# A change to a kernel

A Trainium2 kernel in raw Bass. Each change is traced through the code before it is run; then its result is given, and at the end why.

## The inputs

From the reference program:

~~~python
D_MODEL = 1024
BATCH = 1
SEQ = 128
DEPTH = 2
DEC_BATCH = 1
DEC_SEQ = 512
PAST_LEN = 128
GRID_W = 64
N_EVEN = (DEPTH + 1) // 2
N_ODD = DEPTH // 2
D_MIX = D_MODEL
D_A = D_MIX // 2
H_A = 4
DH_A = D_A // H_A
CHUNK = 128
D_RG = D_MIX // 2
H_RG = 8
BLK_RG = D_RG // H_RG
CONV_W = 4
RG_C = 8.0
HEAD_DIM = 64
N_HEADS = D_MIX // HEAD_DIM
N_KV = 4
GQA = N_HEADS // N_KV
WINDOW = 128
QBLK = 128
ROPE_BASE = 10000.0
D_FF = 4 * D_MODEL
N_MOD = 6
EPS = 1e-6
NEG_INF = -1e30
kernel_name = 'hybrid_dit_gmlp_rglru_swa_step'
~~~

The reference program's inputs, by name, type and shape:

~~~text
x_prompt: float32 [1, 128, 1024]
x_sample: float32 [1, 512, 1024]
c: float32 [1, 1024]
state_rglru: float32 [1, 1, 2, 512]
cache_k: float32 [1, 1, 128, 4, 64]
cache_v: float32 [1, 1, 128, 4, 64]
c_ctx: float32 [1024]
w_mod: float32 [2, 1024, 6144]
b_mod: float32 [2, 6144]
norm_mix_pre: float32 [2, 1024]
norm_mix_post: float32 [2, 1024]
norm_ffn_pre: float32 [2, 1024]
norm_ffn_post: float32 [2, 1024]
w_ffn_in: float32 [2, 1024, 4096]
w_ffn_out: float32 [2, 4096, 1024]
w_in_even: float32 [1, 1024, 2048]
w_out_even: float32 [1, 1024, 1024]
gmlp_norm: float32 [1, 512]
gmlp_ws: float32 [1, 4, 128, 128]
gmlp_bs: float32 [1, 4, 128]
rg_conv_w: float32 [1, 2, 4, 512]
rg_conv_b: float32 [1, 2, 512]
rg_wa: float32 [1, 2, 8, 64, 64]
rg_ba: float32 [1, 2, 512]
rg_wi: float32 [1, 2, 8, 64, 64]
rg_bi: float32 [1, 2, 512]
rg_lambda: float32 [1, 2, 512]
w_qkv: float32 [1, 1024, 1536]
w_out_odd: float32 [1, 1024, 1024]
attn_sink: float32 [1, 16]
~~~

## The kernel

This version passes the check below. Parts that the changes do not touch are left out, as marked.

~~~python
from contextlib import ExitStack
import numpy as np
import concourse.bass as bass
from concourse import mybir
P = 128
D = 1024
KD = D // P
TT = 5
TOK = TT * P
LAT = 4
FF = 4 * D
# ... lines 12 to 17 stand in the diff
EPS = 1e-6
G_MIX, G_FFN, CW, CB, BA, BI, LAM, ST, BS, NCOL = 0, 16, 32, 64, 72, 80, 88, 96, 104, 108
def schedule():
# ... lines 21 to 24 left out
        loads.append(dict(kind=kind, first=n["block"], blocks=blocks, m=n["m"], **spec))
        n["block"] += blocks
        return len(loads) - 1
    def step(kind, uses_a=0, uses_b=0, uses_m=0, frees=0, **spec):
        s = dict(kind=kind, a=n["a"], b=n["b"], m=n["m"], split=[], **spec)
        n["a"] += uses_a
        n["b"] += uses_b
        n["m"] += uses_m
        if frees:
            done = n.setdefault("freed", 0)
            s["split"] = list(range(done + RING, done + RING + frees))
            n["freed"] = done + frees
        s["frees"] = frees
        steps.append(s)
        return s
    pend = []
    def flush():
        if pend:
            layer, c, half, k = pend.pop()
            step("modfin", uses_m=1 if c not in (2, 5) else 2, layer=layer, c=c, half=half, n=k)
    cb = [0]
    def mod(layer, c, half):
# ... lines 47 to 52 left out
    def apair(what, tile, src, col, part=None, ld=None, norm=0):
# ... lines 54 to 57 left out
            return step("A", uses_a=0, what=what, tile=tile, j=j, parts=(0,), fin=False, norm=norm), ld
        return step("A", uses_a=2, frees=2, what=what, tile=tile, j=j, parts=(1,) if part == 1 else (0, 1), fin=True, norm=norm), ld
    def bgroup(what, nb, t, j, ph=None):
        step("B", uses_b=1, frees=4 if t == TT - 1 else 0, what=what, nb=nb, t=t, j=j, ph=ph)
    def bload(src, nb):
        ld = load("bcols", src=src, col=512 * nb, kh=0)
# ... lines 64 to 71 stand in the diff
    def ffn(layer, fillers):
        fill = list(fillers)
        ph = 1 if layer == 0 else 3
# ... lines 75 to 81 stand in the diff
        tiles(2)
        for c in range(FC):
            if c + 1 < FC:
# ... lines 85 to 106 left out
        for half in (0, 1):
# ... lines 108 to 119 left out
    step("root", tile=0)
# ... lines 121 to 129 left out
            step("root", tile=1)
# ... lines 131 to 133 left out
    for t in range(TT):
        bgroup("u", 0, t, j)
        if t == 0:
            step("root", tile=2)
            mod(0, 4, 0)
        if t == 2:
            mod(0, 4, 1)
# ... lines 141 to 149 stand in the diff
        for t in range(TT):
            bgroup("wout", nb, t, j, ph=1)
            if nb == 0 and t in (0, 2):
                mod(0, 2, t // 2)
            if nb == 0 and t == 4:
                flush()
# ... lines 156 to 162 stand in the diff
    for nb in (2, 0, 1):
        j = bload(("w_qkv",), nb)
        for t in range(TT):
            bgroup("qkv", nb, t, j)
            group = n["b"] - 1
            if nb == 2 and t < 2:
                T_(2, TT - 2 + t)
# ... lines 170 to 179 stand in the diff
        step(kind, n=i, g=units[i][0], t=units[i][1], **uses)
    unit("Q", 0, uses_m=1)
# ... lines 182 to 190 left out
    for nb in (0, 1):
        j = bload(("w_out_odd",), nb)
        for t in range(TT):
            bgroup("wout", nb, t, j, ph=3)
            if nb == 0 and t in (0, 2):
                mod(1, 2, t // 2)
            if nb == 0 and t == 4:
                flush()
# ... lines 199 to 205 stand in the diff
    pending = [(i, j) for i, s in enumerate(steps) for j in s["split"] if j < n["block"]]
    for s in steps:
# ... lines 208 to 223 left out
def hybrid_step(nc, A):
    f32, f32r, bf16 = mybir.dt.float32, mybir.dt.float32r, mybir.dt.bfloat16
    ALU, ACT, AX = mybir.AluOpType, mybir.ActivationFunctionType, mybir.AxisListType
    LOADS, STEPS = schedule()
    ctx = ExitStack()
    with ctx:
        def sb(name, shape, dt=f32):
            return ctx.enter_context(nc.sbuf_tensor(name, shape, dt))
# ... lines 232 to 234 left out
        def sem(name):
            return ctx.enter_context(nc.semaphore(name))
        X = sb("X", [P, TT, D])
        EARLY_H = alias("EARLY_H", [P, 4, 2048])
        HH = sb("HH", [P, KD, TOK], f32r)
        HL = sb("HL", [P, KD, TOK], f32r)
# ... lines 241 to 243 left out
        MX = alias("MX", [P, 2 * AS * TOK])
        AH = sb("AH", [P, AS, TOK], f32r)
        AL = sb("AL", [P, AS, TOK], f32r)
        ACC = sb("ACC", [P, TT, D])
        GG = sb("GG", [P, 4, D])
# ... lines 249 to 263 stand in the diff
        NCL = sb("NCL", [P, 8])
        NS = sb("NS", [P, 8])
        SV = sb("SV", [P, TT, 3])
        AST = sb("AST", [P, 2, 6, 4])
# ... lines 268 to 271 left out
        V = ACC[:, :, 512:1024]
        XR = MX[:, 0:2560].rearrange("p (j n) -> p j n", j=4)
        GT = MX[:, 2560:5120].rearrange("p (j n) -> p j n", j=4)
# ... lines 275 to 284 stand in the diff
        ROPE = GGF[:, 512:1024].rearrange("p (w t n) -> p w t n", w=2, t=LAT)
        KTOK = GGF[:, 1024:2048].rearrange("p (s n) -> p s n", s=4)
        Z = GGF.rearrange("p (u h n) -> p u h n", u=2, h=4)
        XCB = sb("XCB", [P, 2 * TOK])
        XC = [XCB[:, i * TOK:(i + 1) * TOK] for i in range(2)]
        JUNK = XCB[:, 0:D]
# ... lines 291 to 300 left out
        raw_in = [sem(f"raw_in{i}") for i in range(RAWN)]
        const_in = [sem(f"const_in{i}") for i in range(14)]
        w_hi, w_lo, mod_read = sem("w_hi"), sem("w_lo"), sem("mod_read")
        a_ready = [sem(f"a_ready{i}") for i in range(2)]
        a_free = [sem(f"a_free{i}") for i in range(2)]
        b_ready = [sem(f"b_ready{i}") for i in range(2)]
# ... lines 307 to 313 stand in the diff
        consts_made = sem("consts_made")
        ysum, xsum, x_new, xn_ready = sem("ysum"), sem("xsum"), sem("x_new"), sem("xn_ready")
# ... lines 316 to 322 stand in the diff
        l1_in = [sem(f"l1_in{i}") for i in range(4)]
        mod_done = sem("mod_done")
        k_out, k_hi, q_hi = sem("k_out"), sem("k_hi"), sem("q_hi")
        qk_ready, v_done = sem("qk_ready"), sem("v_done")
        s_done, z_ready, e_ready, p_ready, nm_ready, es_ready = (sem("s_done"), sem("z_ready"), sem("e_ready"),
                                                                 sem("p_ready"), sem("nm_ready"), sem("es_ready"))
        pt_mm = [sem(f"pt_mm{i}") for i in range(2)]
        pt_ready = sem("pt_ready")
        stored = sem("stored")
        def upto(eng, pair, n):
            eng.wait_ge(pair[n % 2], n // 2 + 1)
        def input_ready(eng, n):
            for half in (0, 1):
                eng.wait_ge(h_lo[half], n)
# ... lines 337 to 342 stand in the diff
            if s["kind"] == "A":
                upto(eng, a_ready, s["a"] + 1)
            elif s["kind"] == "B":
# ... lines 346 to 368 left out
        def dram_view(ld):
            k = ld["kind"]
            if k == "mod":
                w = A["w_mod"][ld["layer"]].rearrange("(p k) n -> p k n", k=KD)
                c0 = ld["c"] * D + ld["half"] * 512
                return w[:, 4 * ld["kh"]:4 * ld["kh"] + 4, c0:c0 + 512]
            if k == "w2":
                w = A["w_ffn_out"][ld["layer"]].rearrange("(k p) n -> p k n", p=P)
                k0 = 4 * ld["c"] + 2 * ld["kh"]
# ... lines 378 to 394 left out
        def m_bank(u):
            return PS[:, 6 + u % 2, :]
# ... lines 397 to 400 left out
        def _(sp):
# ... lines 402 to 417 left out
            for t in range(TT):
                sp.wait_ge(x_new, 3 * TT + t + 1)
                dst = A["y_prompt"][0] if t == 0 else A["y_sample"][0, (t - 1) * P:t * P, :]
# ... lines 421 to 424 left out
        def _(act):
            own = [0]
            def link(ins):
                own[0] += 1
# ... lines 429 to 435 stand in the diff
            act.dma_start(X[:, 1:TT, :], xs).then_inc(const_in[1], 16)
            act.dma_start(SEL[:, :, :], A["sel"]).then_inc(const_in[6], 16)
            act.dma_start(GMN, A["gmlp_norm"].broadcast_to([P, 512])).then_inc(const_in[8], 16)
            act.dma_start(SINK[:, :], A["attn_sink"].broadcast_to([P, 16])).then_inc(const_in[9], 16)
# ... lines 440 to 450 left out
            def split(s):
                for j, freed_by in s["split"]:
                    ld, b = BLOCK_LOAD[j]
# ... lines 454 to 469 stand in the diff
                                upto(act, m_ready, PV_M[i])
                        elif kind:
                            act.wait_ge(x_new, TT)
                        else:
                            act.wait_ge(rg_done, 4)
# ... lines 475 to 499 stand in the diff
                    layer, off = ph // 2, 0 if ph % 2 == 0 else 2
                    if n_:
                        act.wait_ge(h_lo[1], n_)
                    act.wait_ge(mod_done, 2 * ph + 2)
                    act.wait_ge(m_ready[u % 2], u // 2 + 1)
                    for i in range(4):
                        f = 4 + i
                        ins = nc.scalar.activation(HF[:, f, :], m_bank(u)[:, P * i:P * i + P], ACT.Identity,
                                                   scale=MODC[:, layer, off + 1, f, v:v + 1], bias=MODC[:, layer, off, f, v:v + 1])
                    ins.then_inc(m_free[u % 2], 1)
                    cols = slice(t * P, t * P + P)
                    act.wait_ge(m_free[(u - 1) % 2], (u - 1) // 2 + 1)
                    nc.scalar.copy(HH[:, 0:4, cols], HF[:, 0:4, :]).then_inc(h_hi, 1)
# ... lines 513 to 518 stand in the diff
                        if s["what"] == "xr":
                            nc.scalar.copy(XR[:, tile, :], a_bank(a)).then_inc(a_free[a % 2], 1)
                        elif s["what"] == "gate":
                            nc.scalar.activation(GT[:, tile, :], a_bank(a), ACT.Gelu_apprx_tanh).then_inc(a_free[a % 2], 1)
# ... lines 523 to 531 left out
                elif k == "rg":
# ... lines 533 to 535 left out
                    for d in (0, 1):
                        for w, dst, col in ((0, RR[d], BA), (1, II[d], BI)):
                            a = s["a"] + 2 * d + w
                            act.wait_ge(a_ready[a % 2], a // 2 + 1)
                            nc.scalar.activation(dst, a_bank(a), ACT.Sigmoid, bias=PC[:, col + 4 * d + j:col + 4 * d + j + 1])\
                                .then_inc(a_free[a % 2], 1)
                    act.wait_ge(a_free[0], (s["a"] + 3) // 2 + 1)
                    act.wait_ge(a_free[1], (s["a"] + 3) // 2 + 1)
# ... lines 544 to 554 stand in the diff
                    bank = PS[:, 4 + b % 2, :]
                    if s["what"] == "v":
                        act.wait_ge(b_ready[b % 2], b // 2 + 1)
                        nc.scalar.activation(V[:, s["t"], :], bank, ACT.Gelu_apprx_tanh).then_inc(b_free[b % 2], 1)
                        act.wait_ge(b_free[b % 2], b // 2 + 1)
                        link(nc.scalar.activation(U[:, s["t"], :], V[:, s["t"], :], ACT.Square, accum_out=SV[:, s["t"], 0:1]))
                    elif s["what"] == "u":
                        act.wait_ge(b_ready[b % 2], b // 2 + 1)
                        nc.scalar.activation(U[:, s["t"], :], bank, ACT.Gelu_apprx_tanh).then_inc(b_free[b % 2], 1)
# ... lines 564 to 591 stand in the diff
                    nc.scalar.copy(KH[:, :, c:c + P], m_bank(u).rearrange("p (g n) -> p g n", g=NKV)).then_inc(k_hi, 1)
                elif k == "Q":
                    u, i = s["m"], s["n"]
                    act.wait_ge(m_ready[u % 2], u // 2 + 1)
# ... lines 596 to 605 left out
                elif k == "softmax":
# ... lines 607 to 609 left out
                    for h in range(4):
                        nc.scalar.activation(Z[:, z, h, 0:nk], Z[:, z, h, 0:nk], ACT.Exp, scale=0.125,
                                             bias=AST[:, z, 1, h:h + 1], accum_out=AST[:, z, 2, h:h + 1]).then_inc(e_ready, 1)
# ... lines 613 to 645 left out
        def _(dve):
            own = [0]
            V_ = nc.vector
            def link(ins):
                own[0] += 1
                ins.then_inc(dve_done, 1)
                dve.wait_ge(dve_done, own[0])
# ... lines 653 to 658 left out
            def conv(j):
# ... lines 660 to 662 left out
                for d in (0, 1):
# ... lines 664 to 666 left out
                    for sh in (1, 2, 3):
                        for lo, hi in ((0, P), (P, TOK)):
                            dst, src = (slice(lo + sh, hi), slice(lo, hi - sh)) if d == 0 else (slice(lo, hi - sh), slice(lo + sh, hi))
                            ins = V_.scalar_tensor_tensor(XC[d][:, dst], XR[:, j, src], w(3 - sh if d == 0 else sh),
# ... lines 671 to 692 left out
            def remainder(i):
# ... lines 694 to 696 left out
                V_.tensor_tensor(HL[:, 2 * g:2 * g + 2, cols], m_bank(u)[:, 0:256].rearrange("p (k n) -> p k n", k=2),
                                 HH[:, 2 * g:2 * g + 2, cols].bitcast(f32), ALU.subtract).then_inc(m_free[u % 2], 1)
            nmod = nchain = nkt = nscale = 0
            fin_g = 0
            prev_t = None
            for s in STEPS:
                k = s["kind"]
# ... lines 704 to 709 stand in the diff
                    link(V_.tensor_scalar(LG[:, 1, :], lam, -1.0, None, ALU.mult))
                    V_.tensor_tensor(LG[:, 0, :], lam, LG[:, 1, :], ALU.min).then_inc(lam_e, 1)
                    dve.wait_ge(lam_e, 2)
                    e, v, w, acc = LG[:, 1, :], LG[:, 0, :], LG[:, 2, :], LG[:, 3, :]
# ... lines 714 to 718 left out
                    for q in (15, 13, 11, 9, 7, 5, 3, 1):
                        link(V_.tensor_tensor(acc, acc, w, ALU.mult))
                        link(V_.tensor_scalar(acc, acc, 1.0 / q, None, ALU.add))
# ... lines 722 to 736 stand in the diff
                        fin_g += half == 0
                        for v in (0, 1):
                            u = s["m"] + v
                            dve.wait_ge(m_ready[u % 2], u // 2 + 1)
                            dve.wait_ge(gg_in[half], 32 * fin_g)
                            g = GG[:, (0 if c == 2 else 2) + v, 512 * half:512 * half + 512]
                            V_.tensor_tensor(g, m_bank(u), g, ALU.mult).then_inc(m_free[u % 2], 1)
                    else:
                        u = s["m"]
                        dve.wait_ge(m_ready[u % 2], u // 2 + 1)
# ... lines 747 to 773 stand in the diff
                    v = 0 if t == 0 else 1
                    if s["n"]:
                        dve.wait_ge(h_lo[0], s["n"])
                    dve.wait_ge(m_ready[u0 % 2], u0 // 2 + 1)
# ... lines 778 to 784 left out
                elif k == "A":
                    if s["what"] == "xr" and s["fin"] and s["tile"] == 2:
                        conv(0)
                    if s["what"] == "ffn" and s["fin"]:
                        for tile in (s["tile"], s["tile"] + 1):
# ... lines 790 to 792 left out
                            if tile:
                                dve.wait_ge(a_hi, tile)
                                dve.wait_ge(a_lo, tile)
                            V_.tensor_tensor(XC[1], XC[0], XC[0], ALU.mult).then_inc(sq_ready, 1)
                            dve.wait_ge(a_hi, tile + 1)
# ... lines 798 to 810 stand in the diff
                elif k == "root":
# ... lines 812 to 817 stand in the diff
                    V_.tensor_tensor(GT[:, j, :], GT[:, j, :], TH[0], ALU.mult).then_inc(rg_done, 1)
                elif k == "B":
                    b, t, nb, what = s["b"], s["t"], s["nb"], s["what"]
# ... lines 821 to 824 left out
                elif k == "rope":
                    t, nb, b = s["t"], s["nb"], s["group"]
# ... lines 827 to 829 left out
                    dst = ACC[:, t, 512 * nb:512 * nb + 512] if nb < 2 else k_tok(t)
# ... lines 831 to 837 left out
                    else:
# ... lines 839 to 841 left out
                        parts = lambda x, o: x.rearrange("p (h b o f) -> p h b o f", b=2, o=2, f=16)[:, :, :, o, :]
                        link(V_.tensor_tensor(hv(dst), hv(bank), ROPE[:, 0, t - 1, :].unsqueeze(1).broadcast_to([P, heads, HD]), ALU.mult))
                        for o in (0, 1):
                            sn = parts(ROPE[:, 1, t - 1, :], o).broadcast_to([P, heads, 2, 16])
                            ins = V_.tensor_tensor(parts(QK2[:, 0:n], o), parts(bank[:, 0:n], 1 - o), sn, ALU.mult)
# ... lines 847 to 860 left out
                elif k == "G2":
                    t, c = s["t"], s["c"]
                    for nh in (0, 1):
                        b = s["b"] + nh
                        bank = PS[:, 4 + b % 2, :]
                        acc = ACC[:, t, 512 * nh:512 * nh + 512]
                        dve.wait_ge(b_ready[b % 2], b // 2 + 1)
                        if c:
# ... lines 869 to 875 stand in the diff
                    dve.wait_ge(vs_ready, 1)
                    dve.wait_ge(const_in[8], 16)
# ... lines 878 to 899 stand in the diff
                    m0 = mask_start(t)
                    if i == 0:
                        dve.wait_ge(k_out, 16)
                        dve.wait_ge(l1_in[0], 16)
                        dve.wait_ge(const_in[9], 16)
# ... lines 905 to 928 left out
        def _(pe):
            MM = nc.tensor.matmul
            TR = nc.tensor.transpose
# ... lines 932 to 936 left out
            def a_acquire(a):
                if a >= 2:
                    pe.wait_ge(a_free[a % 2], a // 2)
            def b_acquire(b):
                if b >= 2:
                    pe.wait_ge(b_free[b % 2], b // 2)
            def m_acquire(u):
# ... lines 944 to 957 stand in the diff
                    if s["n"] == 0:
                        pe.wait_ge(cl_ready, 1)
                    for kh in (0, 1):
# ... lines 961 to 965 left out
                                     start=(kh == 0), stop=(kh == 1))
                        if kh == 0:
# ... lines 968 to 981 stand in the diff
                        for i in range(4):
                            ins = TR(m_bank(u)[:, P * i:P * i + P], PART[:, P * i:P * i + P], IDN[:, :])
                        ins.then_inc(m_ready[u % 2], 1)
# ... lines 985 to 995 left out
                elif k == "A":
# ... lines 997 to 1002 left out
                    for i, part in order:
# ... lines 1004 to 1007 left out
                        c0, c1 = RANGE[part]
# ... lines 1009 to 1025 left out
                                ins = MM(a_bank(a)[:, c0:c1], BD[:, w, d, j, :], XC[d][:, c0:c1], start=True, stop=True)
                            ins.then_inc(a_ready[a % 2], 1)
                elif k == "B":
# ... lines 1029 to 1035 stand in the diff
                    elif what == "qkv":
                        input_ready(pe, 2 * TT + (t + 1 if nb == 2 else TT))
                    for kt in range(KD):
# ... lines 1039 to 1046 left out
                elif k == "G2":
# ... lines 1048 to 1051 left out
                    for nh in (0, 1):
                        b = s["b"] + nh
                        b_acquire(b)
                        for kt in range(4):
                            j, slot = s["j"] + kt, (32 * s["layer"] + 4 * s["c"] + kt) % AS
                            hs, cols = slice(t * P, t * P + P), slice(512 * nh, 512 * nh + 512)
# ... lines 1058 to 1071 stand in the diff
                        a_acquire(a)
                        for (c0, c1), (t0, t1) in zip(RANGE, ((0, 2), (2, TT))):
                            ins = MM(a_bank(a)[:, c0:c1], WST[:, h, :], V[:, t0:t1, P * h:P * h + P], start=True, stop=True)
# ... lines 1075 to 1086 left out
                elif k == "kT":
# ... lines 1088 to 1097 left out
                            ins = MM(m_bank(u)[half:half + 64, P * g:P * g + P], k_tok(t)[:, HD * g:HD * g + HD], IDN[:, :], start=True, stop=True)
                    ins.then_inc(m_ready[u % 2], 1)
                elif k == "Q":
# ... lines 1101 to 1108 stand in the diff
                        for half in (0, 64):
                            ins = MM(m_bank(u)[half:half + 64, P * h:P * h + P], ACC[:, t, c:c + HD], IDN[:, :], start=True, stop=True)
                    ins.then_inc(m_ready[u % 2], 1)
# ... lines 1112 to 1127 left out
                elif k == "PV":
                    i, g, t = s["n"], s["g"], s["t"]
                    keys = key_tiles(t)
                    base = pv_steps(i)
                    u = s["m"]
# ... lines 1133 to 1138 stand in the diff
                        q = base + kt
                        if q >= 2:
# ... lines 1141 to 1144 left out
                    def values(kt):
# ... lines 1146 to 1175 left out
    return dict(ident=np.eye(P, dtype=np.float32), sel=sel, mask=mask, rope=np.ascontiguousarray(rope))
def kernel(**inputs):
# ... lines 1178 to 1187 left out
    A = {n: nc.dram_tensor(f"in_{n}", a.shape, mybir.dt.from_np(a.dtype), kind="ExternalInput").ap() for n, a in arrays.items()}
    for n, shape in outs.items():
        A[n] = nc.dram_tensor(f"out_{n}", shape, mybir.dt.float32, kind="ExternalOutput").ap()
# ... lines 1191 to 1195 left out
~~~

## The check

Each version is built for the chip and then run in the instruction-level simulator with its race detector on. The run must end, and the outputs must be finite and agree with the reference within bounds. A version can fail by a data race, a semaphore race, a deadlock, NaN or inf, wrong values, a read of memory that it has not written, or a refusal by the build. The simulator fills memory that was never written with NaN and refuses most reads of bytes that still belong to an earlier tile.

## Change 1, to the kernel above

~~~diff
--- before.py
+++ after.py
@@ -12,6 +12,7 @@
 FC = FF // 512
 HD = 64
 NKV = 4
+N_MOD = 6
 RAWN = 2
 RING = 6
 AS = 6
@@ -64,8 +65,10 @@
         load("bcols", src=src, col=512 * nb, kh=1)
         return loads[ld]["first"]
     tcount = [0]
-    def P_(ph, t):
-        step("P", ph=ph, t=t, yb=n["b"] - 1)
+    def P_(ph, t, parts=("post", "pre")):
+        for part in parts:
+            if (part == "post" and ph) or (part == "pre" and ph < 4):
+                step(part, ph=ph, t=t, yb=n["b"] - 1)
     def T_(ph, t):
         step("T", uses_m=2, ph=ph, t=t, n=tcount[0])
         tcount[0] += 1
@@ -75,7 +78,6 @@
         def tiles(nt, part=None, ld=None):
             return apair("ffn", nt + 32 * layer, ("w1", layer), nt * P, part, ld, ph)[1]
         ld = tiles(0, 0)
-        T_(ph, TT - 2)
         mod(*fill.pop(0))
         T_(ph, TT - 1)
         tiles(0, 1, ld)
@@ -141,9 +143,9 @@
             step("rg", uses_a=4, tile=3)
         if t == 3:
             step("root", tile=3)
-    step("wsin")
+            step("vnorm", uses_m=1)
     flush()
-    step("gmlp", uses_a=4, uses_m=1)
+    step("gmlp", uses_a=4)
     step("ya", uses_m=TT)
     for nb in (0, 1):
         j = bload(("w_out_even",), nb)
@@ -156,7 +158,10 @@
             if nb:
                 if t > 1:
                     T_(1, t - 2)
-                P_(1, t)
+                P_(1, t, ("post",))
+                if t == TT - 1:
+                    T_(1, TT - 2)
+                P_(1, t, ("pre",))
     ffn(0, [(0, 5, 0), (0, 5, 1)] + [(1, c, h) for c in (0, 1, 3, 4) for h in (0, 1)])
     step("l1in")
     k_use = None
@@ -170,10 +175,11 @@
             if nb == 2 and t:
                 k_use = n["m"]
                 step("kT", uses_m=1, t=t - 1, group=group - 1)
+            if nb == 0 and t == 0:
+                step("kT", uses_m=1, t=TT - 1)
+                step("kT", uses_m=1, t=TT)
             step("rope", nb=nb, t=t, group=group, pu=k_use - 1 if nb == 2 and t > 2 else None)
         if nb == 2:
-            step("kT", uses_m=1, t=TT - 1)
-            step("kT", uses_m=1, t=TT)
             step("kvout", group=group - t)
     units = [(g, t) for t in range(TT) for g in range(NKV)]
     def unit(kind, i, **uses):
@@ -199,7 +205,10 @@
             if nb:
                 if t > 1:
                     T_(3, t - 2)
-                P_(3, t)
+                P_(3, t, ("post",))
+                if t == TT - 1:
+                    T_(3, TT - 2)
+                P_(3, t, ("pre",))
     ffn(1, [(1, 5, 0), (1, 5, 1)])
     mod_step = {ld: i for i, s in enumerate(steps) if s["kind"] == "mod" for ld in (s["ld"], s["ld"] + 1)}
     owner = [i for i, ld in enumerate(loads) for _ in range(ld["blocks"])]
@@ -249,15 +258,15 @@
         QS = alias("QS", [P, 2, 512], f32r)
         HF = sb("HF", [P, KD, P])
         PART = sb("PART", [P, 512])
-        BMR = sb("BMR", [2, 512])
+        BMR = sb("BMR", [1, 512])
         IDN = sb("IDN", [P, P])
         SEL = sb("SEL", [P, 2, P])
         CC = sb("CC", [P, 2, KD])
         CSG = sb("CSG", [P, 2, KD])
         CL = sb("CL", [P, KD, 32])
         MODC = sb("MODC", [P, 2, 4, KD, 2])
-        SHEET = sb("SHEET", [NCOL, P])
         PC = sb("PC", [P, NCOL])
+        BC = sb("BC", [P, 2, N_MOD * KD])
         STAT = sb("STAT", [P, TT, 6])
         EPSC = sb("EPSC", [P, 1])
         LG = sb("LG", [P, 4, 8])
@@ -275,10 +284,10 @@
         BD = MX[:, 5120:7168].rearrange("p (w d j n) -> p w d j n", w=2, d=2, j=4)
         GMN = MX[:, 7168:7680]
         GGF = GG[:, :, :].rearrange("p v n -> p (v n)")
-        RG = [GGF[:, i * TOK:(i + 1) * TOK] for i in range(6)] + [HF[:, :, :].rearrange("p k n -> p (k n)")[:, 0:TOK]]
-        RR, II, TH, DD = RG[0:2], RG[2:4], RG[4:6], RG[6]
-        WST = GG[:, 2, 0:512].rearrange("p (h n) -> p h n", h=4)
-        WSR = GG[:, 2, 512:1024].rearrange("p (h n) -> p h n", h=4)
+        RG = [GGF[:, i * TOK:(i + 1) * TOK] for i in range(6)]
+        RR, II, TH = RG[0:2], RG[2:4], RG[4:6]
+        WST, WSR = HF[:, 0:4, :], HF[:, 4:8, :]
+        SHEET, SHEET2 = HF[0:NCOL, 0, :], HF[0:2 * N_MOD * KD, 1, :]
         KH = AH[:, :, :].rearrange("p s n -> p (s n)")[:, 0:3072].rearrange("p (g n) -> p g n", g=NKV)
         KL = AL[:, :, :].rearrange("p s n -> p (s n)")[:, 0:3072].rearrange("p (g n) -> p g n", g=NKV)
         QK2 = GGF[:, 0:512]
@@ -307,7 +316,7 @@
         b_free = [sem(f"b_free{i}") for i in range(2)]
         m_ready = [sem(f"m_ready{i}") for i in range(2)]
         m_free = [sem(f"m_free{i}") for i in range(2)]
-        bmr_in, bmr_free = sem("bmr_in"), sem("bmr_free")
+        bmr_in = sem("bmr_in")
         gg_in = [sem(f"gg_in{i}") for i in range(2)]
         dve_done, act_done = sem("dve_done"), sem("act_done")
         cl_ready, lam_e, lam_ready, csg = sem("cl_ready"), sem("lam_e"), sem("lam_ready"), sem("csg")
@@ -316,7 +325,7 @@
         h_hi = sem("h_hi")
         h_lo = [sem(f"h_lo{i}") for i in range(2)]
         sq_ready, a_hi, a_lo = sem("sq_ready"), sem("a_hi"), sem("a_lo")
-        xc_ready, ea_ready, q_ready, root_ready, rg_done = (sem("xc_ready"), sem("ea_ready"), sem("q_ready"), sem("root_ready"),
+        xc_ready, ea_ready, t_ready, root_ready, rg_done = (sem("xc_ready"), sem("ea_ready"), sem("t_ready"), sem("root_ready"),
                                                             sem("rg_done"))
         vs_ready, vn_ready, wst_in = sem("vs_ready"), sem("vn_ready"), sem("wst_in")
         mix_hi, mix_lo = sem("mix_hi"), sem("mix_lo")
@@ -337,6 +346,10 @@
         CHUNK_B = [s["b"] + 1 for s in STEPS if s["kind"] == "G2" and s["t"] == TT - 1]
         PV_M = [s["m"] for s in STEPS if s["kind"] == "PV"]
         KT_M = [s["m"] for s in STEPS if s["kind"] == "kT"][-1]
+        GATE_M = [s["m"] for s in STEPS if s["kind"] == "modfin" and s["c"] in (2, 5)]
+        PART_M = [s["m"] + (s["c"] in (2, 5)) for s in STEPS if s["kind"] == "modfin"]
+        MOD_M = [s["m"] for s in STEPS if s["kind"] == "mod"]
+        YA_M = [s["m"] for s in STEPS if s["kind"] == "ya"][0]
         Q_M = [s["m"] for s in STEPS if s["kind"] == "Q"]
         QKV_B = [s["b"] for s in STEPS if s["kind"] == "B" and s["what"] == "qkv"][-1]
         def step_done(eng, s):
@@ -429,7 +442,8 @@
                 ins.then_inc(act_done, 1)
                 act.wait_ge(act_done, own[0])
             xs = A["x_sample"][0].rearrange("(t p) n -> p t n", p=P)
-            act.dma_start(SHEET[:, :], A["sheet"]).then_inc(const_in[2], 16)
+            act.dma_start(SHEET, A["sheet"]).then_inc(const_in[2], 16)
+            act.dma_start(SHEET2, A["b_mod"].rearrange("l (k n) -> (l k) n", n=P)).then_inc(const_in[10], 16)
             act.dma_start(IDN[:, :], A["ident"]).then_inc(const_in[5], 16)
             act.dma_start(CC[:, 0, :], A["c_ctx"].rearrange("(p k) -> p k", k=KD)).then_inc(const_in[3], 16)
             act.dma_start(CC[:, 1, :], A["c"][0].rearrange("(p k) -> p k", k=KD)).then_inc(const_in[4], 16)
@@ -454,16 +468,16 @@
                     raw_arrived(act, ld)
                     step_done(act, freed_by)
                     nc.scalar.copy(ring_view(WH, ld, j), w_view(ld, b)).then_inc(w_hi, 1)
-            cnt = dict(nx=0)
+            ngate = 0
             for s in STEPS:
                 k = s["kind"]
                 if k == "mod":
-                    if s["n"]:
-                        act.wait_ge(bmr_free, s["n"])
-                    c0 = s["c"] * D + 512 * s["half"]
-                    act.dma_start(BMR[:, :], A["b_mod"][s["layer"]:s["layer"] + 1, c0:c0 + 512].broadcast_to([2, 512]))\
-                        .then_inc(bmr_in, 16)
                     if s["c"] in (2, 5):
+                        if ngate:
+                            upto(act, m_ready, GATE_M[ngate - 1] + 1)
+                        ngate += 1
+                        c0 = s["c"] * D + 512 * s["half"]
+                        act.dma_start(BMR[:, :], A["b_mod"][s["layer"]:s["layer"] + 1, c0:c0 + 512]).then_inc(bmr_in, 16)
                         half, kind = s["half"], 0 if s["c"] == 2 else 2
                         if s["layer"] == 1:
                             for i in (18, 19):
@@ -475,25 +489,25 @@
                         g = A["norm_mix_post" if kind == 0 else "norm_ffn_post"][s["layer"]:s["layer"] + 1, 512 * half:512 * half + 512]
                         for v in (0, 1):
                             act.dma_start(GG[:, kind + v, 512 * half:512 * half + 512], g.broadcast_to([P, 512])).then_inc(gg_in[half], 16)
-                if k == "P":
+                if k == "post":
+                    ph, t = s["ph"], s["t"]
+                    b = s["yb"]
+                    act.wait_ge(b_free[b % 2], b // 2 + 1)
+                    if ph % 2 == 0:
+                        act.wait_ge(a_lo, 16 * ph)
+                    link(nc.scalar.activation(JUNK, ACC[:, t, :], ACT.Square, accum_out=STAT[:, t, 0:1]))
+                    nc.scalar.activation(STAT[:, t, 1:2], STAT[:, t, 0:1], ACT.Sqrt, scale=1.0 / D, bias=EPSC[:, :])\
+                        .then_inc(ysum, 1)
+                elif k == "pre":
                     ph, t = s["ph"], s["t"]
                     if ph:
-                        b = s["yb"]
-                        act.wait_ge(b_free[b % 2], b // 2 + 1)
-                        if ph % 2 == 0:
-                            act.wait_ge(a_lo, 16 * ph)
-                        link(nc.scalar.activation(JUNK, ACC[:, t, :], ACT.Square, accum_out=STAT[:, t, 0:1]))
-                        nc.scalar.activation(STAT[:, t, 1:2], STAT[:, t, 0:1], ACT.Sqrt, scale=1.0 / D, bias=EPSC[:, :])\
-                            .then_inc(ysum, 1)
-                        act.wait_ge(x_new, cnt["nx"] + 1)
-                        cnt["nx"] += 1
+                        act.wait_ge(x_new, (ph - 1) * TT + t + 1)
                     else:
                         act.wait_ge(const_in[0] if t == 0 else const_in[1], 16)
                         act.wait_ge(consts_made, 3)
-                    if ph < 4:
-                        link(nc.scalar.activation(JUNK, X[:, t, :], ACT.Square, accum_out=STAT[:, t, 3:4]))
-                        nc.scalar.activation(STAT[:, t, 4:5], STAT[:, t, 3:4], ACT.Sqrt, scale=1.0 / D, bias=EPSC[:, :])\
-                            .then_inc(xsum, 1)
+                    link(nc.scalar.activation(JUNK, X[:, t, :], ACT.Square, accum_out=STAT[:, t, 3:4]))
+                    nc.scalar.activation(STAT[:, t, 4:5], STAT[:, t, 3:4], ACT.Sqrt, scale=1.0 / D, bias=EPSC[:, :])\
+                        .then_inc(xsum, 1)
                 elif k == "T":
                     ph, t, n_ = s["ph"], s["t"], s["n"]
                     u, v = s["m"] + 1, min(s["t"], 1)
@@ -513,6 +527,9 @@
                     act.wait_ge(m_free[u % 2], u // 2 + 1)
                     nc.scalar.copy(HH[:, 4:8, cols], HF[:, 4:8, :]).then_inc(h_hi, 1)
                 elif k == "A" and s["fin"]:
+                    if s["what"] == "xr" and s["tile"] == 2:
+                        input_ready(act, TT)
+                        act.dma_start(WSR, A["gmlp_ws"][0].rearrange("h p q -> p h q")).then_inc(wst_in, 16)
                     for i in (0, 1):
                         a, tile = s["a"] + i, s["tile"] + i
                         act.wait_ge(a_ready[a % 2], a // 2 + 1)
@@ -544,11 +561,10 @@
                     act.wait_ge(lam_ready, 1)
                     for d in (0, 1):
                         c = 4 * d + j
-                        link(nc.scalar.activation(TH[d], RR[d], ACT.Tanh, scale=NCL[:, c:c + 1]))
+                        nc.scalar.activation(TH[d], RR[d], ACT.Tanh, scale=NCL[:, c:c + 1]).then_inc(t_ready, 1)
+                        act.wait_ge(t_ready, 2 * j + d + 1)
                         nc.scalar.activation(RR[d], RR[d], ACT.Exp, scale=LG[:, 3, c:c + 1]).then_inc(ea_ready, 1)
-                elif k == "root":
                     for d in (0, 1):
-                        act.wait_ge(q_ready, 2 * s["tile"] + d + 1)
                         nc.scalar.activation(TH[d], TH[d], ACT.Sqrt).then_inc(root_ready, 1)
                 elif k == "B":
                     b = s["b"]
@@ -564,28 +580,27 @@
                     elif s["what"] == "qkv" and s["nb"] == 2:
                         act.wait_ge(b_ready[b % 2], b // 2 + 1)
                         nc.scalar.copy(vv(s["t"]), PS[:, 4 + b % 2, 256:512]).then_inc(v_done, 1)
-                elif k == "wsin":
-                    act.wait_ge(rg_done, 4)
-                    act.dma_start(WSR, A["gmlp_ws"][0].rearrange("h p q -> p h q")).then_inc(wst_in, 16)
-                    with nc.allow_non_contiguous_dma(reason="1024 state values, features on the partitions"):
-                        act.dma_start(A["new_state"], NS[:, :]).then_inc(stored, 16)
                 elif k == "l1in":
                     upto(act, b_ready, CHUNK_B[FC - 1])
                     act.dma_start(MASK, A["mask"]).then_inc(l1_in[0], 16)
                     act.dma_start(ROPE, A["rope"].rearrange("p (w t n) -> p w t n", w=2, t=LAT)).then_inc(l1_in[1], 16)
                     act.dma_start(k_tok(TT), A["cache_k"][0, 0].rearrange("p g d -> p (g d)")).then_inc(l1_in[2], 16)
                     act.dma_start(vv(TT), A["cache_v"][0, 0].rearrange("p g d -> p (g d)")).then_inc(l1_in[3], 16)
-                elif k == "gmlp":
+                elif k == "vnorm":
                     act.wait_ge(act_done, own[0])
                     nc.scalar.activation(SV[:, :, 1:2], SV[:, :, 0:1], ACT.Sqrt, scale=1.0 / 512, bias=EPSC[:, :]).then_inc(vs_ready, 1)
+                elif k == "gmlp":
+                    act.wait_ge(rg_done, 4)
+                    with nc.allow_non_contiguous_dma(reason="1024 state values, features on the partitions"):
+                        act.dma_start(A["new_state"], NS[:, :]).then_inc(stored, 16)
+                    upto(act, b_ready, s["b"] - 1)
+                    for j in range(4):
+                        nc.scalar.copy(HH[:, 4 + j, :], GT[:, j, :]).then_inc(mix_hi, 1)
                 elif k == "ya":
                     for t in range(TT):
                         u = s["m"] + t
                         act.wait_ge(m_ready[u % 2], u // 2 + 1)
                         nc.scalar.copy(HH[:, 0:4, t * P:t * P + P], m_bank(u).rearrange("p (k n) -> p k n", k=4)).then_inc(mix_hi, 1)
-                    act.wait_ge(rg_done, 4)
-                    for j in range(4):
-                        nc.scalar.copy(HH[:, 4 + j, :], GT[:, j, :]).then_inc(mix_hi, 1)
                 elif k == "kT":
                     u, c = s["m"], P * key_slot(s["t"])
                     act.wait_ge(m_ready[u % 2], u // 2 + 1)
@@ -704,6 +719,7 @@
                 if k == "sheet":
                     u = s["m"]
                     dve.wait_ge(m_ready[u % 2], u // 2 + 1)
+                    V_.tensor_copy(BC[:, :, :].rearrange("p l k -> p (l k)"), m_bank(u)[:, P:P + 2 * N_MOD * KD])
                     V_.tensor_copy(PC[:, :], m_bank(u)[:, 0:NCOL]).then_inc(m_free[u % 2], 1)
                     dve.wait_ge(m_free[u % 2], u // 2 + 1)
                     lam = PC[:, LAM:LAM + 8]
@@ -722,15 +738,13 @@
                     link(V_.tensor_tensor(acc, acc, v, ALU.mult))
                     link(V_.tensor_scalar(v, lam, 0.0, 8.0, ALU.min, ALU.mult))
                     link(V_.scalar_tensor_tensor(acc, acc, -16.0, v, ALU.mult, ALU.add))
-                    V_.tensor_scalar(NCL[:, :], acc, -1.0, None, ALU.mult).then_inc(lam_ready, 1)
+                    V_.tensor_scalar(NCL[:, :], acc, -0.5, None, ALU.mult).then_inc(lam_ready, 1)
                 elif k == "mod":
                     u = s["m"]
-                    nmod += 1
-                    dve.wait_ge(bmr_in, 16 * nmod)
                     dve.wait_ge(m_ready[u % 2], u // 2 + 1)
+                    if s["n"]:
+                        upto(dve, m_ready, PART_M[s["n"] - 1])
                     V_.tensor_copy(PART[:, :], m_bank(u)).then_inc(m_free[u % 2], 1)
-                    dve.wait_ge(m_free[u % 2], u // 2 + 1)
-                    V_.tensor_tensor(PART[0:2, :], PART[0:2, :], BMR[:, :], ALU.add).then_inc(bmr_free, 1)
                 elif k == "modfin":
                     layer, c, half = s["layer"], s["c"], s["half"]
                     if c in (2, 5):
@@ -747,27 +761,30 @@
                         src = m_bank(u).rearrange("p (i g w) -> p i w g", i=4, g=4)[:, :, 0:2, :]
                         dst = modc(layer, c)[:, 4 * half:4 * half + 4, :]
                         V_.tensor_reduce(dst, src, AX.X, ALU.add).then_inc(m_free[u % 2], 1)
+                        dve.wait_ge(m_free[u % 2], u // 2 + 1)
+                        k0 = KD * c + 4 * half
+                        bias = BC[:, layer, k0:k0 + 4].unsqueeze(2).broadcast_to([P, 4, 2])
+                        link(V_.tensor_tensor(dst, dst, bias, ALU.add))
                         if c in (1, 4):
-                            dve.wait_ge(m_free[u % 2], u // 2 + 1)
                             g0 = (G_MIX if c == 1 else G_FFN) + 8 * layer + 4 * half
                             V_.scalar_tensor_tensor(dst[:, :, 0], dst[:, :, 0], 1.0, PC[:, g0:g0 + 4], ALU.add, ALU.mult)
                             V_.scalar_tensor_tensor(dst[:, :, 1], dst[:, :, 1], 1.0, PC[:, g0:g0 + 4], ALU.add, ALU.mult)\
                                 .then_inc(mod_done, 1)
                             nscale += 1
                             dve.wait_ge(mod_done, nscale)
-                elif k == "P":
+                elif k == "post":
                     ph, t = s["ph"], s["t"]
-                    if ph:
-                        nchain += 1
-                        dve.wait_ge(ysum, nchain)
-                        link(V_.reciprocal(STAT[:, t, 2:3], STAT[:, t, 1:2]))
-                        gain = GG[:, (0 if ph in (1, 3) else 2) + (t > 0), :]
-                        link(V_.scalar_tensor_tensor(ACC[:, t, :], ACC[:, t, :], STAT[:, t, 2:3], gain, ALU.mult, ALU.mult))
-                        V_.tensor_tensor(X[:, t, :], X[:, t, :], ACC[:, t, :], ALU.add).then_inc(x_new, 1)
-                    if ph < 4:
-                        dve.wait_ge(xsum, ph * TT + t + 1)
-                        link(V_.reciprocal(STAT[:, t, 5:6], STAT[:, t, 4:5]))
-                        V_.tensor_scalar(ACC[:, t, :], X[:, t, :], STAT[:, t, 5:6], None, ALU.mult).then_inc(xn_ready, 1)
+                    nchain += 1
+                    dve.wait_ge(ysum, nchain)
+                    link(V_.reciprocal(STAT[:, t, 2:3], STAT[:, t, 1:2]))
+                    gain = GG[:, (0 if ph in (1, 3) else 2) + (t > 0), :]
+                    link(V_.scalar_tensor_tensor(ACC[:, t, :], ACC[:, t, :], STAT[:, t, 2:3], gain, ALU.mult, ALU.mult))
+                    V_.tensor_tensor(X[:, t, :], X[:, t, :], ACC[:, t, :], ALU.add).then_inc(x_new, 1)
+                elif k == "pre":
+                    ph, t = s["ph"], s["t"]
+                    dve.wait_ge(xsum, ph * TT + t + 1)
+                    link(V_.reciprocal(STAT[:, t, 5:6], STAT[:, t, 4:5]))
+                    V_.tensor_scalar(ACC[:, t, :], X[:, t, :], STAT[:, t, 5:6], None, ALU.mult).then_inc(xn_ready, 1)
                 elif k == "T":
                     ph, t, u0 = s["ph"], s["t"], s["m"]
                     layer, off = ph // 2, 0 if ph % 2 == 0 else 2
@@ -798,13 +815,9 @@
                             V_.tensor_tensor(AL[:, slot, :], XC[1], AH[:, slot, :].bitcast(f32), ALU.subtract).then_inc(a_lo, 1)
                 elif k == "rg":
                     j = s["tile"]
-                    if j == 0:
-                        input_ready(dve, TT)
                     for d in (0, 1):
-                        dve.wait_ge(ea_ready, 2 * j + d + 1)
-                        link(V_.tensor_tensor(DD, RR[d], RR[d], ALU.mult))
-                        V_.scalar_tensor_tensor(TH[d], DD, 1.0, TH[d], ALU.add, ALU.mult).then_inc(q_ready, 1)
-                        dve.wait_ge(q_ready, 2 * j + d + 1)
+                        a = s["a"] + 2 * d + 1
+                        upto(dve, a_free, a)
                         link(V_.tensor_tensor(II[d], II[d], XC[d], ALU.mult))
                     if j < 3:
                         conv(j + 1)
@@ -812,6 +825,7 @@
                     j = s["tile"]
                     for d in (0, 1):
                         dve.wait_ge(root_ready, 2 * j + d + 1)
+                        link(V_.scalar_tensor_tensor(TH[d], RR[d], 1.0, TH[d], ALU.add, ALU.mult))
                         link(V_.tensor_tensor(II[d], II[d], TH[d], ALU.mult))
                         scans(d, j)
                     link(V_.tensor_tensor(TH[0], TH[0], TH[1], ALU.add))
@@ -869,7 +883,7 @@
                             V_.tensor_tensor(acc, acc, bank, ALU.add).then_inc(b_free[b % 2], 1)
                         else:
                             V_.tensor_copy(acc, bank).then_inc(b_free[b % 2], 1)
-                elif k == "gmlp":
+                elif k == "vnorm":
                     u = s["m"]
                     dve.wait_ge(m_ready[u % 2], u // 2 + 1)
                     V_.tensor_copy(WST, m_bank(u).rearrange("p (h n) -> p h n", h=4)).then_inc(m_free[u % 2], 1)
@@ -878,22 +892,22 @@
                     link(V_.reciprocal(SV[:, :, 2:3], SV[:, :, 1:2]))
                     for t in range(TT):
                         V_.scalar_tensor_tensor(V[:, t, :], V[:, t, :], SV[:, t, 2:3], GMN, ALU.mult, ALU.mult).then_inc(vn_ready, 1)
+                elif k == "gmlp":
                     for h in range(4):
                         a = s["a"] + h
                         dve.wait_ge(a_ready[a % 2], a // 2 + 1)
                         uh = U[:, :, P * h:P * h + P]
                         V_.scalar_tensor_tensor(uh, a_bank(a).rearrange("p (t n) -> p t n", t=TT), PC[:, BS + h:BS + h + 1], uh,
                                                 ALU.add, ALU.mult).then_inc(a_free[a % 2], 1)
+                        dve.wait_ge(mix_hi, h + 1)
+                        V_.tensor_tensor(HL[:, 4 + h, :], GT[:, h, :], HH[:, 4 + h, :].bitcast(f32), ALU.subtract).then_inc(mix_lo, 1)
                 elif k == "ya":
                     for t in range(TT):
                         u = s["m"] + t
-                        dve.wait_ge(mix_hi, t + 1)
+                        dve.wait_ge(mix_hi, 4 + t + 1)
                         cols = slice(t * P, t * P + P)
                         V_.tensor_tensor(HL[:, 0:4, cols], m_bank(u).rearrange("p (k n) -> p k n", k=4),
                                          HH[:, 0:4, cols].bitcast(f32), ALU.subtract).then_inc(m_free[u % 2], 1)
-                    for j in range(4):
-                        dve.wait_ge(mix_hi, TT + j + 1)
-                        V_.tensor_tensor(HL[:, 4 + j, :], GT[:, j, :], HH[:, 4 + j, :].bitcast(f32), ALU.subtract).then_inc(mix_lo, 1)
                 elif k == "softmax":
                     i, t, z = s["n"], s["t"], s["n"] % 2
                     nk = P * len(key_tiles(t))
@@ -944,14 +958,17 @@
                 if u >= 2:
                     pe.wait_ge(m_free[u % 2], u // 2)
             RANGE = ((0, 256), (256, TOK))
-            ntiles = 0
+            ntiles = ngate = 0
             pe.wait_ge(const_in[5], 16)
             for s in STEPS:
                 k = s["kind"]
                 if k == "sheet":
                     pe.wait_ge(const_in[2], 16)
                     u = s["m"]
-                    TR(m_bank(u)[:, 0:NCOL], SHEET[:, :], IDN[0:NCOL, 0:NCOL]).then_inc(m_ready[u % 2], 1)
+                    pe.wait_ge(const_in[10], 16)
+                    TR(m_bank(u)[:, 0:NCOL], SHEET, IDN[0:NCOL, 0:NCOL])
+                    nb = 2 * N_MOD * KD
+                    TR(m_bank(u)[:, P:P + nb], SHEET2, IDN[0:nb, 0:nb]).then_inc(m_ready[u % 2], 1)
                 elif k == "mod":
                     u = s["m"]
                     m_acquire(u)
@@ -968,14 +985,17 @@
                             ins.then_inc(mod_read, 1)
                     ins.then_inc(m_ready[u % 2], 1)
                 elif k == "modfin":
-                    pe.wait_ge(bmr_free, s["n"] + 1)
+                    upto(pe, m_free, MOD_M[s["n"]])
                     if s["c"] in (2, 5):
+                        ngate += 1
+                        pe.wait_ge(bmr_in, 16 * ngate)
                         if s["c"] == 2 and s["layer"] == 0 and s["half"] == 0:
                             pe.wait_ge(const_in[6], 16)
                         for v in (0, 1):
                             u = s["m"] + v
                             m_acquire(u)
-                            MM(m_bank(u), SEL[:, v, :], PART[:, :], start=True, stop=True).then_inc(m_ready[u % 2], 1)
+                            MM(m_bank(u), SEL[:, v, :], PART[:, :], start=True, stop=False)
+                            MM(m_bank(u), SEL[0:1, 0, :], BMR[:, :], start=False, stop=True).then_inc(m_ready[u % 2], 1)
                     else:
                         u = s["m"]
                         m_acquire(u)
@@ -1029,7 +1049,9 @@
                     b, t, nb, what = s["b"], s["t"], s["nb"], s["what"]
                     b_acquire(b)
                     if what == "wout":
-                        pe.wait_ge(mix_lo, 4)
+                        if s["ph"] == 1 and nb == 0:
+                            pe.wait_ge(mix_lo, 4)
+                            upto(pe, m_free, YA_M + t)
                         if s["ph"] == 3:
                             upto(pe, m_free, PV_M[-2])
                             upto(pe, m_free, PV_M[-1])
@@ -1058,14 +1080,16 @@
                             ins = split3(PS[:, 4 + b % 2, :], (AH[:, slot, hs], AL[:, slot, hs]),
                                          (WH[:, j % RING, cols], WL[:, j % RING, cols]), kt == 0, kt == 3)
                         ins.then_inc(b_ready[b % 2], 1)
-                elif k == "gmlp":
+                elif k == "vnorm":
                     u = s["m"]
                     m_acquire(u)
                     pe.wait_ge(wst_in, 16)
                     for h in range(4):
                         ins = TR(m_bank(u)[:, P * h:P * h + P], WSR[:, h, :], IDN[:, :])
                     ins.then_inc(m_ready[u % 2], 1)
-                    pe.wait_ge(m_free[u % 2], u // 2 + 1)
+                    vnorm_m = u
+                elif k == "gmlp":
+                    upto(pe, m_free, vnorm_m)
                     pe.wait_ge(vn_ready, TT)
                     for h in range(4):
                         a = s["a"] + h
@@ -1101,8 +1125,8 @@
                     u, g, t = s["m"], s["g"], s["t"]
                     m_acquire(u)
                     if s["n"] == 0:
-                        upto(pe, b_free, QKV_B - 1)
-                        upto(pe, b_free, QKV_B)
+                        upto(pe, b_free, QKV_B - LAT)
+                    if s["n"] == NKV:
                         pe.wait_ge(qk_ready, 3 * LAT)
                     for h in range(4):
                         c = HD * (4 * g + h)
@@ -1133,6 +1157,8 @@
                     m_acquire(u)
                     pe.wait_ge(p_ready, 4 * (i + 1))
                     if i == 0:
+                        upto(pe, b_free, QKV_B - 1)
+                        upto(pe, b_free, QKV_B)
                         pe.wait_ge(v_done, TT)
                         pe.wait_ge(l1_in[3], 16)
                     def transposed(kt):
~~~

### Trace

1. Hunks in order.
 - `N_MOD`; `P_` split into `post`/`pre`; `T_(ph, TT-2)` moved from `ffn` to before the last `pre`.
 - `wsin` dropped; `vnorm` (one m bank) placed after `root` 3, at u tile t=3; `gmlp` keeps four a banks.
 - kT 4 and kT 5 moved behind qkv group nb=0, t=0.
 - `BMR` becomes [1,512]; `BC` [P,2,48] added; `SHEET`, `SHEET2`, `WST`, `WSR` aliased on `HF`; `DD` removed.
 - `bmr_free` and `q_ready` removed, `t_ready` added; `GATE_M`, `PART_M`, `MOD_M`, `YA_M` added.
 - ACT: BMR load for gates only, WSR load at xr tile 2, tanh/exp/sqrt all in `rg`, GT copied to HH in `gmlp`.
 - DVE: BC copy, NCL factor -0.5, bias add in `modfin`, new `rg`/`root`, HL from GT in `gmlp`.
 - PE: two sheet transposes, two-matmul gate, `wout` waits per tile, Q waits reduced, b-bank waits moved to PV 0.

2. SHEET2. `b_mod` gives 2*48=96 rows of 128, which fit `HF[0:96, 1, :]`. The transpose goes to columns 128..223 of the bank and PC to 0..107, which are disjoint. PE waits for const_in[2] and const_in[10]. Column l*48+8c+4half+i holds feature 1024c+512half+128i+p, which is what `k0 = KD * c + 4 * half` selects. The old bias entered PART rows 0 and 1, one group of four; the reduce over g added it once. The new add after the reduce does so once as well. `m_free` orders reduce before add, and `link` orders add before scale. Closed.

3. Gate bias. `SEL[0:1, 0, :]` is used for both v. The reduce view `(i g w)` with w 0:2 puts vector v at row 32g+v, so row 0 of the selector for v=0 should be all ones. The construction of `sel` is left out, but the old sum over PART rows requires it. K=1 against BMR [1,512] writes 512 fp32, one bank. `start=True` then `start=False` on the same columns accumulates, as the Trainium skill states in its PSUM page.

4. BMR and PART reuse. ACT waits for m_ready of the previous gate's second bank, `GATE_M[ngate-1] + 1`, before the next DMA; PE waits for bmr_in 16, 32, and so on. Could DVE wait in `mod` n for `PART_M[n-1]` while that modfin stands later? The old code had no other guard on PART, so modfin n-1 must precede mod n in the list; otherwise PART would have been overwritten. No cycle follows. PE's `upto(pe, m_free, MOD_M[n])` waits for the PART copy.

5. RG arithmetic. With y=-log a, old: sqrt(tanh(y)(1+a²)) = sqrt(1-a²). New: NCL is half, TH=sqrt(tanh(y/2)). Since 1-a=tanh(y/2)(1+a), sqrt(1-a²)=TH(1+a), which is `(RR + 1.0) * TH`. The values agree.

6. RG ordering. ACT: tanh increments t_ready, 2j+d+1 is awaited, exp follows, then sqrt with root_ready. DVE root waits root_ready 2j+d+1; exp stands ahead on ACT's strict FIFO. For II, DVE waits for a_free of a=s.a+1 and s.a+3, the II sigmoids. The last also implies that PE has read XC before `conv(j + 1)`. The guard of ACT against overwriting RR while root j runs lies in left-out lines 533-535. `scans` is left out too.

7. HF as WSR/WST. The load waits `input_ready(act, TT)`, so five tiles are through both halves and HF is idle. PE transposes HF[4:8] into the m bank, and DVE copies it to HF[0:4]. The next HF writer is T(1,0); by then DVE has passed all a_ready of gmlp, so the WST reads are over. DD no longer writes HF. Closed.

8. HH/HL in `gmlp`. ACT waits for rg_done 4 and b_ready of group s.b-1, which is u tile 4, the last reader of HH. DVE writes HL[4+h] after a_ready of a later PE instruction. mix_hi runs 1..4 here, then 5..9 in `ya`, matching `4 + t + 1`. PE wout waits mix_lo 4 and m_free of YA_M+t for t=0..4 in nb=0; nb=1 inherits these. Closed.

9. U in `gmlp`. Formerly vs_ready came after all five u Gelus. Now vs_ready comes after t=3 only. For h=0, DVE reads `uh = U[:, :, 0:128]`, tile 4 included, after waiting only a_ready. PE's gmlp waits vn_ready, the vnorm bank and an old a_free. What orders ACT's Gelu of tile 4? `mix_hi` 1 is awaited only after that read; it covers h=1..3.

10. Following it further: u tile 4 has `frees=4`, so its split range is done+6..done+9, starting with the last two blocks of wout nb=0. ACT makes WH by `nc.scalar.copy(...).then_inc(w_hi, 1)` after `step_done`. No split call stands at the head of ACT's step loop, so it follows the Gelu if it belongs to this step. The instruction that makes the low half must read WH and so wait for w_hi. If DVE does so at the end of u tile 4 or in the modfin that follows, the FIFO order on ACT orders U. The placement (lines 208-223) and the call that makes the low half are left out, so this is probable rather than shown.

11. post/pre. ACT waits x_new (ph-1)*5+t+1: ph=1 gives 1..5, ph=3 gives 11..15, equal to the old counter. T(1,3) needs pre(1,3), earlier in the list; its HH columns were last read by wout nb=1, t=3, ahead of it on PE. mod_done 4 comes from c=1 and c=4, both flushed. T order 0..4 is preserved, and ACT, DVE and PE share one step order, so no cycle appears.

12. Q and kT. The last qkv groups are QKV_B-4..QKV_B, so `QKV_B - LAT` is nb=1, t=0. Units 0..3 have t=0 and read ACC tile 0 only. Unit 4, t=1, waits qk_ready 12. PV 0 waits both b_free before using banks 4/5. kT 4 reads k tokens, whose rope is already issued, and kT 5 the cached keys; Z, which overlays KTOK, is written in softmax after PE's later score work and k_out.

13. PE `vnorm`: WSR was requested many steps before; `vnorm_m` is set before `gmlp` reads it. The m bank index at t=3 lies between mod(0,4,1) and its modfin, in the same order on every engine. SBUF growth: BC adds 384 bytes while SHEET's 512 go away.

14. Weighing: the riskiest new access is DVE's first gmlp product on U tile 4. Only the w_hi chain of the split freed by u tile 4 appears to close it, and that chain is partly unprinted. Otherwise it would be a data race between ACT and DVE. All other counts close, so the forecast is a pass, with the race as the main alternative.

Verdict before the run: it passes the check (chance of passing: 64 in 100).

### Result

The version failed with a data race.

~~~text
RaceCondition: Single-core race (core 0)
READ(ACC) without proper synchronization with prior op WRITE(ACC) which is Activation instruction #142, but this READ is only synchronized with Activation instructions through #141.
Prior Instruction I-614 : ACT Activation wait:S[b_ready1]>=5 out=[dt.float32@ACC_set+4096:[[5120, 128], [1, 512]]] in=[dt.float32@PS_set+2560:[[4096, 128], [1, 512]], 0, 1, 0] func=ActivationFunctionType.Gelu_apprx_tanh  update:S[b_free1]++1
Current Instruction I-3079 : DVE TensorScalarPtr wait:S[a_ready0]>=13 out=[dt.float32@ACC_set:[[5120, 128], [1024, 5], [1, 128]]] in=[dt.float32@PS_set+256:[[4096, 128], [1, 640]], dt.float32@PC_set+104:[[108, 128], [1, 1]], dt.float32@ACC_set:[[5120, 128], [1024, 5], [1, 128]]] op0=AluOpType.add reverse0=False op1=AluOpType.mult reverse1=False apply_transpose=False is_tensor_scalar_addr=False is_scalar_tensor_tensor=True is_tensor_tensor_scan=False negate_second_output=False  update:S[a_free0]++1
~~~

## Trying a fix

Step 9 found it, and the chain that step 10 hoped for does not hold. I-614 is the Gelu of u tile 4 (group 9: `b_ready1` >= 5, ACC offset 4096); I-3079 is gmlp's h=0 product. DVE needs a wait for that group's `b_free`.

~~~diff
--- before.py
+++ after.py
@@ -894,4 +894,5 @@
                         V_.scalar_tensor_tensor(V[:, t, :], V[:, t, :], SV[:, t, 2:3], GMN, ALU.mult, ALU.mult).then_inc(vn_ready, 1)
                 elif k == "gmlp":
+                    upto(dve, b_free, s["b"] - 1)
                     for h in range(4):
                         a = s["a"] + h
~~~

No B group stands between u tile 4 and gmlp, so `s["b"] - 1` is 9 and the wait is `b_free[1]` >= 5, which only that Gelu completes. It precedes gmlp on PE and ACT and needs nothing from this DVE step, so no cycle appears. No count or space changes. The remaining risk is a later fault that the first one hid, in the moved kT steps, the reduced Q waits or the early T steps, all resting partly on left-out lines. Chance of passing: 77 in 100.

The patched version passed the check.

The pass confirms that the missing wait was the fault and that no second fault lay behind it in the simulator; the patched version was not run on a chip. The patch cures the fault with one wait on the group that the product reads. It keeps `vnorm` at t=3 and gives up only the chance of the DVE starting h=0 before that Gelu ends. Moving `vnorm` behind t=4 would also order them, but would undo that placement.

## Why change 1 failed

Before the change, `vs_ready` was incremented in ACT's `gmlp` step, behind all five u Gelus in its in-order queue, so `dve.wait_ge(vs_ready, 1)` covered tile 4 as well.

The deciding rule, that engines are ordered only through semaphores, comes from the Trainium skill's overview, which calls unsynced access to the same memory a real hazard. A late Gelu could let the product use old U data or could overwrite the product.

The trace in hindsight. Step 9 found the exact pair and asked the right question. Step 10 then called it probable, not shown, that "the FIFO order on ACT orders U", through a `w_hi` wait placed in unprinted lines. That needs the DVE to await a WH copy issued after the Gelu and before h=0, which the message refutes.

Step 14 kept that chain as the closing line and forecast a pass. The printed code already showed that the change moved `vs_ready` ahead of u tile 4, left `uh = U[:, :, P * h:P * h + P]` spanning all tiles, and put no printed wait on ACT in its place. `upto(act, b_ready, s["b"] - 1)` guards HH on ACT's side and gives the DVE nothing before h=0.

To carry over. When a step that signals another engine is moved earlier in an engine's queue, list every access that its semaphore used to cover. For each instruction that the signal no longer follows and that such an access conflicts with, find a wait before the access on that instruction or on a later compute instruction of the same in-order queue, directly or through a third engine. Treat a wait that only left-out lines could hold as not yet found.
